# A change to a kernel

A Trainium2 kernel in Tile. Each change is traced through the code before it is run; then its result is given, and at the end why.

## The inputs

From the reference program:

~~~python
D_MODEL = 1024
BATCH = 1
SEQ = 1024
DEPTH = 1
GRID_W = 64
CTX_LEN = 256
GLA_HEADS = 4
GLA_DK = 64
GLA_DV = 128
GLA_WIDTH = GLA_HEADS * GLA_DV
GATE_RANK = 16
GATE_NORMALIZER = 16.0
CHUNK = 64
POOL_WINDOWS = (2, 4, 8, 16)
POOL_GROUP = 128
POOL_WIDTH = POOL_GROUP * len(POOL_WINDOWS)
MIX_WIDTH = GLA_WIDTH + POOL_WIDTH
Q_COLS = GLA_HEADS * GLA_DK
K_COLS = GLA_HEADS * GLA_DK
V_COLS = GLA_WIDTH
G_COLS = GLA_WIDTH
A_COLS = 2 * GATE_RANK
P_COLS = POOL_WIDTH
OFF_K = Q_COLS
OFF_V = OFF_K + K_COLS
OFF_G = OFF_V + V_COLS
OFF_A = OFF_G + G_COLS
OFF_P = OFF_A + A_COLS
IN_COLS = OFF_P + P_COLS
N_GROUPS = 4
EXPERTS_PER_GROUP = 8
N_EXPERTS = N_GROUPS * EXPERTS_PER_GROUP
TOP_K_INNER = 2
D_EXPERT = 256
EPS = 1e-6
kernel_name = "hybrid_gla_pool_hmoe_prefix_dit"
_drawn_inputs = setup_inputs
def setup_inputs(seed: int = 0) -> dict:
    key = jax.random.key(seed)
    ks = jax.random.split(key, 24)
    f32 = jnp.float32
    def nrm(k, shape, s):
        return jax.random.normal(k, shape, f32) * s
    D = D_MODEL
    return {
        "x": nrm(ks[0], (BATCH, SEQ, D), 1.0),
        "c": nrm(ks[1], (BATCH, D), 1.0),
        "ctx": nrm(ks[2], (BATCH, CTX_LEN, D), 1.0),
        "c_ctx": nrm(ks[3], (D,), 1.0),
        "w_ada": nrm(ks[4], (DEPTH, D, 6 * D), D ** -0.5),
        "b_ada": nrm(ks[5], (DEPTH, 6 * D), 0.02),
        "norm1_g": 1.0 + nrm(ks[6], (DEPTH, D), 0.02),
        "w_in": nrm(ks[7], (DEPTH, D, IN_COLS), D ** -0.5),
        "w_decay": nrm(ks[8], (DEPTH, 2, GATE_RANK, GLA_HEADS * GLA_DK), GATE_RANK ** -0.5),
        "b_decay": nrm(ks[9], (DEPTH, 2, GLA_HEADS * GLA_DK), 0.1),
        "gla_norm_g": 1.0 + nrm(ks[10], (DEPTH, GLA_DV), 0.02),
        "w_pool": nrm(ks[11], (DEPTH, len(POOL_WINDOWS), POOL_GROUP, POOL_GROUP), POOL_GROUP ** -0.5),
        "pool_scale": 1.0 + nrm(ks[12], (DEPTH, POOL_WIDTH), 0.02),
        "w_out": nrm(ks[13], (DEPTH, MIX_WIDTH, D), MIX_WIDTH ** -0.5),
        "norm2_g": 1.0 + nrm(ks[14], (DEPTH, D), 0.02),
        "w_router_group": nrm(ks[15], (DEPTH, D, N_GROUPS), D ** -0.5),
        "w_router_expert": nrm(ks[16], (DEPTH, D, N_EXPERTS), D ** -0.5),
        "w_expert_in": nrm(ks[17], (DEPTH, N_EXPERTS, D, 2 * D_EXPERT), D ** -0.5),
        "w_expert_out": nrm(ks[18], (DEPTH, N_EXPERTS, D_EXPERT, D), D_EXPERT ** -0.5),
        "final_norm_g": 1.0 + nrm(ks[19], (D,), 0.02),
    }
def setup_inputs(seed=0):
    import zlib
    import numpy as np
    out = dict(_drawn_inputs(seed))
    spreads = {}
    factors = {}
    for name, (base, spread) in spreads.items():
        noise = np.random.default_rng([zlib.crc32(name.encode()), seed]).standard_normal(out[name].shape)
        drawn = base * np.exp(spread * noise) if base else spread * noise
        out[name] = __import__('jax').numpy.asarray(drawn.astype(out[name].dtype))
    for name, factor in factors.items():
        out[name] = (out[name] * factor).astype(out[name].dtype)
    return out
~~~

## The kernel

This version passes the check below. Parts that the changes do not touch are left out, as marked.

~~~python
import itertools
from contextlib import ExitStack
import concourse.bass as bass
import concourse.tile as tile
from concourse import mybir
from concourse.bass import ds
from concourse._compat import with_exitstack
F32 = mybir.dt.float32
F32R = mybir.dt.float32r
BF = mybir.dt.bfloat16
I32 = mybir.dt.int32
U32 = mybir.dt.uint32
AF = mybir.ActivationFunctionType
OP = mybir.AluOpType
AX = mybir.AxisListType
PSUM = bass.MemoryType.PSUM
DRAM = bass.MemoryType.DRAM
P = 128
D = 1024
NT = 8
NCT = 2
H = 4
E = 32
EPS = 1e-6
# ... lines 25 to 40 stand in the diff
BIG = 1.0e6
O_ID, O_MF, O_MB, O_CF, O_CB, O_DM, O_LE = (128 * j for j in range(7))
O_IND = 896
O_S2 = 898
O_TRI = 900
O_IO = 1028
O_I8 = 1156
O_TOK = 1164
O_RK = 1165
O_CP = O_RK + E
O_X = O_CP + E
O_TH = O_X + NX
O_TL = O_TH + NT
N_CST = O_TL + 1
def constants():
    import numpy as np
    s = np.arange(P)[:, None]
    t = np.arange(P)[None, :]
    c = np.zeros((P, N_CST), np.float32)
    half = P // 2
    c[:, O_ID:O_ID + P] = s == t
    c[:, O_MF:O_MF + P] = ((s <= t).astype(np.float32) - (s < half)) / 16.0
    c[:, O_MB:O_MB + P] = ((s >= t).astype(np.float32) - (s >= half)) / 16.0
    c[:, O_CF:O_CF + P] = (s > t) / 16.0
    c[:, O_CB:O_CB + P] = (s < t) / 16.0
    c[:, O_DM:O_DM + P] = 1.0 + (s == t)
    c[:, O_LE:O_LE + P] = s <= t
    c[:, O_IO:O_IO + P] = t
    c[:, O_TRI:O_TRI + P] = s < t
    c[:half, O_IND] = 1.0 / 16.0
    c[half:, O_IND + 1] = 1.0 / 16.0
    for j in range(4):
        c[32 * j, O_S2] = 1.0
        c[32 * j + 1, O_S2 + 1] = 1.0
    c[:, O_I8:O_I8 + 8] = np.arange(8)[None, :] - 1000.0
    c[:, O_TOK] = np.arange(P) + 1.0
    c[:, O_RK:O_RK + E] = PLACES
    c[:, O_CP:O_CP + E] = [CAPS[r] for r in PLACES]
    c[:, O_X:O_X + NX] = np.arange(NX)[None, :]
    c[:, O_TH:O_TH + NT] = 4 * np.arange(NT)[None, :] + s // 32
    c[:, O_TL] = np.arange(P) % 32
    inv = np.zeros((4, 16, 64), np.float32)
    for g, w in enumerate((2, 4, 8, 16)):
        lo = w // 2
        hi = w - 1 - lo
        cnt = []
        for n in (16, 64):
            i = np.arange(n)
            cnt.append(np.clip(i + hi + 1, 0, n) - np.clip(i - lo, 0, n))
        inv[g] = 1.0 / (cnt[0][:, None] * cnt[1][None, :]).astype(np.float32)
    return c, inv.reshape(4, 1024)
def row_bcast(ap_row, n, parts=P):
    return bass.AP(tensor=ap_row.tensor, offset=ap_row.offset, ap=[[0, parts], [1, n]])
@with_exitstack
def hybrid_layer(ctx, tc, x, c, ctx_in, c_ctx, w_ada, b_ada, norm1_g, w_in, w_decay, b_decay, gla_norm_g,
                 w_pool, pool_scale, w_out, norm2_g, w_rg, w_re, w_e_in, w_e_out, final_g, cst_d, inv_d, out):
    nc = tc.nc
    ve, sc, gp, te, sy = nc.vector, nc.scalar, nc.gpsimd, nc.tensor, nc.sync
    x = x[0]
    ctx_in = ctx_in[0]
    w_ada = w_ada[0]
    b_ada = b_ada[0]
    w_in = w_in[0]
    w_out = w_out[0]
    w_e_in = w_e_in[0]
    w_e_out = w_e_out[0]
    out = out[0]
    const = ctx.enter_context(tc.tile_pool(name="const", bufs=1))
    dram = ctx.enter_context(tc.tile_pool(name="scratch", bufs=1, space=DRAM))
    kvb_d = [dram.tile([P, 1280], F32, name=f"kvb_d{i}") for i in range(NT)]
    g_d = [dram.tile([P, 512], F32, name=f"g_d{i}") for i in range(NT)]
    mod_d = dram.tile([4096], F32, name="mod_d")
    h2_d = dram.tile([D, D], F32, name="h2_d")
    x2_d = dram.tile([D, D], F32, name="x2_d")
    tab_d = dram.tile([P, NX, 4], I32, name="tab_d")
    ident = const.tile([P, P], F32, name="ident")
# ... lines 117 to 126 left out
    rowp = phr.enter_context(tc.tile_pool(name="rowp", bufs=1, side="right"))
# ... lines 128 to 147 left out
    def split(hi, lo, src, en=ve):
        sc.activation(hi, src, AF.Copy)
        en.tensor_tensor(lo, src, hi.bitcast(F32), OP.subtract)
    ps = ctx.enter_context(tc.tile_pool(name="ps", bufs=1, space=PSUM))
    turn = {}
    def bank(*banks):
        turn[banks] = (turn.get(banks, -1) + 1) % len(banks)
        b = banks[turn[banks]]
        return ps.tile([P, 512], F32, name=f"bank{b}", tag=f"bank{b}")
# ... lines 157 to 160 left out
    def spread(dst, vec, k0):
        for j in range(4):
            te.matmul(dst[:, j * P:(j + 1) * P], lhsT=ident[0:8, k0 + j:k0 + j + 1].to_broadcast([8, P]), rhs=vec,
# ... lines 164 to 173 left out
    def load_split(pool, cols, tag, kper=2, w=w_in, bufs=4):
        n = sum(b - a for a, b in cols)
        his, los = [], []
        def step(kk):
# ... lines 178 to 184 left out
            hi = pool.tile([P, kper, n], F32R, name=tag + "h", tag=tag + "h", bufs=bufs)
            lo = pool.tile([P, kper, n], F32R, name=tag + "l", tag=tag + "l", bufs=bufs)
            split(hi, lo, raw)
            for j in range(kper):
                his.append(hi[:, j])
                los.append(lo[:, j])
# ... lines 191 to 203 left out
    def ada_row(b, g, k):
# ... lines 205 to 210 left out
        wt = rowp.tile([P, D], F32, name="wat", bufs=3)
        sy.dma_start(wt, w_ada[k * P:(k + 1) * P, D * g:D * (g + 1)])
        for j in range(4):
            te.matmul(acc[32 * j:32 * j + 32, 0:256], lhsT=cT[:, k, :], rhs=wt[:, 256 * j:256 * (j + 1)],
# ... lines 215 to 218 left out
    with tc.tile_pool(name="pp", bufs=2) as pp, \
# ... lines 220 to 234 left out
        def x_T(i, tags):
            xs = xts[i]
            for b in range(2):
                pt = bank(tags[(2 * i + b) % len(tags)])
                for j in range(4):
                    k = 4 * b + j
                    te.transpose(pt[:, j * P:(j + 1) * P], xs[:, k * P:(k + 1) * P], ident)
# ... lines 242 to 247 left out
        def ada_load(kp):
# ... lines 249 to 251 left out
            for kk in range(2):
                for s in range(2):
# ... lines 254 to 258 left out
                    wa[kp].append(t)
# ... lines 260 to 279 left out
        def wp_split(kp):
            hi = pp.tile([P, 2, 512], F32R, name="wph", bufs=4)
            lo = pp.tile([P, 2, 512], F32R, name="wpl", bufs=4)
            split(hi, lo, wraw[kp])
            for j in range(2):
                wph[2 * kp + j] = hi[:, j]
                wpl[2 * kp + j] = lo[:, j]
        def affine(en, k, lo, hi, t):
            en.tensor_scalar(hall[:, k, lo:hi], hall[:, k, lo:hi], Acol[:, t, k:k + 1], Scol[:, t, k:k + 1],
# ... lines 289 to 297 left out
        def pool_mm(acc, half, k, gs):
            hh, hl = ph_[half, k]
            for g in gs:
                cs = slice(g * P, (g + 1) * P)
                te.matmul(acc[g], lhsT=wph[k][:, cs], rhs=hh, start=(k == 0), stop=False)
                te.matmul(acc[g], lhsT=wpl[k][:, cs], rhs=hh, start=False, stop=False)
            for g in gs:
                cs = slice(g * P, (g + 1) * P)
# ... lines 306 to 314 left out
        sy.dma_start(ident, cst_d[:, 0:P])
# ... lines 316 to 327 left out
        te.transpose(pc[:, 0:16], cc, ident[:16, :16])
        te.transpose(pc[:, 16:44], vec, ident[:28, :28])
        ve.tensor_copy(cT[:, :, 0:2], pc[:, 0:16].rearrange("p (t k) -> p k t", t=2))
        ve.tensor_copy(vcol, pc[:, 16:44])
        ve.tensor_scalar(sccol, sccol, 1.0, None, op0=OP.add)
# ... lines 333 to 431 left out
    def pool_group(g):
        w = (2, 4, 8, 16)[g]
        lo = w // 2
# ... lines 435 to 440 left out
        gp.memset(cur[:, :, 0:lo], 0.0)
        gp.memset(cur[:, :, lo + 64:], 0.0)
        gp.tensor_copy(cur[:, :, lo:lo + 64], src.rearrange("p (r c) -> p r c", c=64))
        bufs = [b, a]
        d = 1
        while d < w:
# ... lines 447 to 451 left out
            else:
                nr = 16 + w
                r = bufs[0][:, 0:nr * 64].rearrange("p (r c) -> p r c", c=64)
                gp.memset(r[:, 0:lo], 0.0)
                gp.memset(r[:, lo + 16:], 0.0)
                gp.tensor_tensor(r[:, lo:lo + 16], cur[:, :, 0:64], cur[:, :, d:d + 64], OP.add)
# ... lines 458 to 515 left out
    def state_step(lo, n, i, prev, last):
        q = slice(lo, lo + 64)
# ... lines 518 to 525 left out
    with tc.tile_pool(name="kv", bufs=2) as kv:
# ... lines 527 to 537 left out
        def decay_in(n):
# ... lines 539 to 544 left out
            te.transpose(pa[0:33, 0:P], aext, ident)
# ... lines 546 to 652 left out
    iota, i8, tok0, places, caps, xnum, tokh, tokl = (csl[:, o - O_IO:o - O_IO + n] for o, n in
                                          ((O_IO, P), (O_I8, 8), (O_TOK, 1), (O_RK, E), (O_CP, E), (O_X, NX), (O_TH, NT), (O_TL, 1)))
# ... lines 655 to 657 left out
    def logit_part(src):
        pt = bank(6, 4, 5)
        for j in range(4):
            te.transpose(pt[:, j * P:(j + 1) * P], src[:, j * P:(j + 1) * P], ident)
# ... lines 662 to 667 left out
    def out_proj(i, w):
# ... lines 669 to 672 left out
        (gp if i and w is not wo else ve).tensor_tensor(hl, src, hh.bitcast(F32), OP.subtract)
        return bank(2) if w is wo else bank(0, 2), (hh, hl)
    with tc.tile_pool(name="qp", bufs=2) as qp:
# ... lines 676 to 685 left out
        def router_cols():
            pt = bank(6, 4, 5)
            te.transpose(pt[:, 0:24], rows, ident[:24, :24])
# ... lines 689 to 715 left out
        def qk_T(i):
# ... lines 717 to 719 left out
            for dst, src in ((s["q"], s["qb"]), (s["k"], s["kb"])):
                pt = bank(6, 4, 5)
                for h in range(H):
                    te.transpose(pt[:, h * P:(h + 1) * P], src[:, h * P:(h + 1) * P], ident)
                if src is s["qb"]:
                    sc.activation(dst, pt, AF.Copy)
                else:
                    ve.tensor_copy(dst, pt)
        def scores(i):
            s = at[i]
            pf, pbk = bank(0), bank(1)
            for d, dst in ((1, pbk), (0, pf)):
                for h in range(H):
                    te.matmul(dst[:, h * P:(h + 1) * P], lhsT=s["k"][64 * d:64 * d + 64, h * P:(h + 1) * P],
                              rhs=s["q"][64 * d:64 * d + 64, h * P:(h + 1) * P], start=True, stop=True)
            am = s["a"] = qp.tile([P, H, P], F32, name="am", bufs=1)
            sc.activation(am.rearrange("p h t -> p (h t)"), pbk, AF.Copy)
            ve.copy_predicated(am, mle[:, None, :].to_broadcast([P, H, P]), pf.rearrange("p (h t) -> p h t", h=H))
            (ve if i < 2 else gp).tensor_tensor(am, am, dmask[:, None, :].to_broadcast([P, H, P]), OP.mult)
        def mix_heads(i):
            s = at[i]
            po = bank(7)
            for h in range(H):
                hsl = slice(h * P, (h + 1) * P)
                te.matmul(po[:, hsl], lhsT=s["q"][:, hsl], rhs=dS[:, i, h], start=True, stop=False)
                te.matmul(po[:, hsl], lhsT=s["a"][:, h], rhs=s["v"][h], start=False, stop=True)
            og = s["o"] = qp.tile([P, H, P], F32, name="og", bufs=1)
            sc.activation(og.rearrange("p h t -> p (h t)"), po, AF.Square)
            ss = qp.tile([P, H], F32, name="oss")
            ve.tensor_reduce(ss, og, AX.X, OP.add)
            rms_rstd(ss, ss, H, float(P))
            ve.tensor_tensor(og, po.rearrange("p (h t) -> p h t", h=H), ss[:, :, None].to_broadcast([P, H, P]), OP.mult)
            (ve if i < 2 else gp).tensor_tensor(og, og, s["g"].rearrange("p (h t) -> p h t", h=H), OP.mult)
        def mix_out(i):
            pt = bank(6, 4, 5)
            for h in range(H):
                te.transpose(pt[:, h * P:(h + 1) * P], at[i]["o"][:, h], ident)
            sc.activation(mix[:, i, 0:4], pt.rearrange("p (h t) -> p h t", h=H), AF.Copy)
        def out0(i):
            ts_ = slice(i * P, (i + 1) * P)
            xr = qp.tile([P, 512], F32, name="xr")
            sy.dma_start(xr, x[ts_, 0:512])
            po, hs = out_proj(i, wo)
            tokproj(po, hs, wo)
            x2 = at[i]["x2"] = qp.tile([P, 512], F32, name="x2h")
            ve.tensor_tensor(x2, po, gta[:, 0:512], OP.mult)
            ve.tensor_tensor(x2, x2, xr, OP.add)
            sy.dma_start(x2_d[ts_, 0:512], x2)
            sc.activation(xr, x2, AF.Square, accum_out=ss0[:, i:i + 1])
        def logit0(i):
            pt = logit_part(at[i]["x2"])
            xT = qp.tile([P, 4, P], F32, name="xT")
            sc.activation(xT, pt.rearrange("p (j t) -> p j t", j=4), AF.Copy)
            at[i]["xT"] = xT
        def logit0_mm(i):
            sc.activation(lga[:, i], logit_mm(0, at[i]["xT"]), AF.Copy)
        with tc.manual_schedule(engines={mybir.EngineType.PE}):
            qk_rows(0)
            router_cols()
            for half in range(2):
                pool_mix(half)
            router_bias()
            stages = ((mix_out, 3), (mix_heads, 2), (scores, 1), (qk_T, 0), (logit0_mm, 6), (logit0, 5), (out0, 4))
            for n in range(NT + 6):
                if n + 1 < NT:
                    qk_rows(n + 1)
                if n < 4:
                    wo_steps[n]()
                if n == 3:
                    sc.dma_start(gta, row_bcast(mod_d[0:D], D))
                if n == 6:
                    sc.dma_start(shm, row_bcast(mod_d[D:2 * D], D))
                    sc.dma_start(scm, row_bcast(mod_d[2 * D:3 * D], D))
                    for b in range(2):
                        ns = slice(b * 512, (b + 1) * 512)
                        n2b = qp.tile([P, 512], F32, name="xr")
                        sc.dma_start(n2b, row_bcast(norm2_g[0, ns], 512))
                        ve.scalar_tensor_tensor(scm[:, ns], scm[:, ns], 1.0, n2b, op0=OP.add, op1=OP.mult)
                for stage, lag in stages:
                    if 0 <= n - lag < NT:
                        stage(n - lag)
    phs.close()
# ... lines 802 to 808 stand in the diff
    nxm = late.tile([P, 1], I32, name="nxm")
    one = late
    w1p = ctx.enter_context(tc.tile_pool(name="w1p", bufs=1, side="right"))
    ohall = one.tile([P, NT, 2, E], F32, name="ohall")
    ohb = one.tile([P, NT, E], BF, name="ohb")
    wgt = one.tile([P, NT, 2], F32, name="wgt")
    posall = one.tile([P, NT, 2], F32, name="posall")
    tok = one.tile([P, NT], F32, name="tok")
    rst = one.tile([P, NT], F32, name="rst")
    for i in range(NT):
        gp.tensor_scalar(tok[:, i:i + 1], tok0, i * P - 1 - BIG, None, op0=OP.add)
    ph2 = ExitStack()
    op = ph2.enter_context(tc.tile_pool(name="op", bufs=2))
    rt = ph2.enter_context(tc.tile_pool(name="rt", bufs=1))
    x2b = [op.tile([P, D], F32, name=f"x2b{j}", bufs=1) for j in range(3)]
    h2b = [op.tile([P, D], F32, name=f"h2b{j}", bufs=1) for j in range(2)]
    xTb = [op.tile([P, 4, P], F32, name=f"xTb{j}", bufs=1) for j in range(2)]
    tsum = bank(7)[:, 0:6 * E]
    iota_b = one.tile([P, P], BF, name="iota_b")
    gp.tensor_copy(iota_b, iota)
    tot = one.tile([P, E], BF, name="tot")
    def first(t, val, top, n):
        for i in range(val.shape[1]):
            ve.scalar_tensor_tensor(t[:, i], val[:, i], top[:, i], i8[:, 0:n], op0=OP.is_ge, op1=OP.mult)
    def route(a, b):
        m = b - a
        rs = slice(a, b)
        def tl(name, *shape):
            return rt.tile([P, m, *shape], F32, name=name, tag=name)
        lg = lga[:, rs]
        gm = tl("gm", 1)
        ve.tensor_reduce(gm[:, :, 0], lg[:, :, 0:4], AX.X, OP.max)
        G = tl("G", 4)
        first(G, lg[:, :, 0:4], gm, 4)
        mn = tl("mn", 2)
        ve.tensor_reduce(mn[:, :, 0], G, AX.X, OP.min)
        ve.tensor_tensor(G, i8[:, None, 0:4].to_broadcast([P, m, 4]), mn[:, :, 0:1].to_broadcast([P, m, 4]), OP.is_equal)
        gsel = tl("gsel", 4, 8)
        ve.tensor_tensor(gsel, lg[:, :, 4:36].rearrange("p i (g e) -> p i g e", g=4),
                         G[:, :, :, None].to_broadcast([P, m, 4, 8]), OP.mult)
        s8 = tl("s8", 8)
        ve.tensor_reduce(s8, gsel.rearrange("p i g e -> p i e g"), AX.X, OP.add)
        top = tl("top", 8)
        for i in range(m):
            ve.max(top[:, i], s8[:, i])
        yield
        O = tl("O", 2, 8)
        for ch in range(2):
            first(O[:, :, ch], s8, top[:, :, ch:ch + 1], 8)
        ve.tensor_reduce(mn[:, :, 0], O[:, :, 0], AX.X, OP.min)
        for i in range(m):
            ve.scalar_tensor_tensor(O[:, i, 1], O[:, i, 1], mn[:, i, 0:1], O[:, i, 1], op0=OP.not_equal, op1=OP.mult)
        ve.tensor_reduce(mn[:, :, 1], O[:, :, 1], AX.X, OP.min)
        yield
        for ch in range(2):
            ve.tensor_tensor(O[:, :, ch], i8[:, None, :].to_broadcast([P, m, 8]),
                             mn[:, :, ch:ch + 1].to_broadcast([P, m, 8]), OP.is_equal)
        for ch in range(2):
            ve.tensor_tensor(ohall[:, rs, ch].rearrange("p i (g e) -> p i g e", g=4),
                             G[:, :, :, None].to_broadcast([P, m, 4, 8]),
                             O[:, :, ch][:, :, None, :].to_broadcast([P, m, 4, 8]), OP.mult)
        ve.tensor_tensor(ohb[:, rs], ohall[:, rs, 0], ohall[:, rs, 1], OP.add)
        yield
        eg = tl("eg", 4)
        ve.tensor_tensor(eg, lg[:, :, 0:4], gm.to_broadcast([P, m, 4]), OP.subtract)
        e2 = tl("e2", 1)
        ve.tensor_tensor(e2, top[:, :, 1:2], top[:, :, 0:1], OP.subtract)
        sc.activation(eg, eg, AF.Exp)
        sc.activation(e2, e2, AF.Exp)
        den = tl("den", 1)
        ve.tensor_reduce(den[:, :, 0], eg, AX.X, OP.add)
        ve.scalar_tensor_tensor(den, e2, 1.0, den, op0=OP.add, op1=OP.mult)
        ve.reciprocal(wgt[:, rs, 0:1], den)
        ve.tensor_tensor(wgt[:, rs, 1:2], wgt[:, rs, 0:1], e2, OP.mult)
    def total(a):
# ... lines 884 to 897 left out
    def place(a, b, pc):
        m = b - a
        rs = slice(a, b)
# ... lines 901 to 915 left out
    def weights(a, b, V):
        rest = rt.tile([P, b - a, 2], F32, name="rest", tag="rest")
        part = rt.tile([P, b - a, 2, 3], BF, name="part", tag="part")
        gp.tensor_copy(part[:, :, :, 0], wgt[:, a:b])
        gp.tensor_tensor(rest, wgt[:, a:b], part[:, :, :, 0], OP.subtract)
        gp.tensor_copy(part[:, :, :, 1], rest)
        gp.tensor_tensor(rest, rest, part[:, :, :, 1], OP.subtract)
        gp.tensor_copy(part[:, :, :, 2], rest)
        for k in range(3):
            gp.tensor_tensor(V[:, :, :, 3 + k], ohall[:, a:b],
                             part[:, :, :, k:k + 1].to_broadcast([P, b - a, 2, E]), OP.mult)
    def finish_idx(ix, tokens):
        ve.tensor_scalar(ix, tokens, BIG, None, op0=OP.add)
# ... lines 929 to 956 left out
    def out1_in(i):
        ts_ = slice(i * P, (i + 1) * P)
# ... lines 959 to 983 left out
        pt = logit_part(x2b[i % 3][:, 512:])
# ... lines 985 to 988 left out
    with tc.manual_schedule(engines={mybir.EngineType.PE, mybir.EngineType.DVE}):
# ... lines 990 to 1024 left out
        i = NT - 1
        next(rB)
        logit1(i)
        pcum = counts(3, 5)
        SB = place(3, 5, pcum)
        total(5)
        next(rB, None)
        VB = values(3, 5)
        weights(3, 5, VB)
        out1_h2(i)
        logit1_mm(i)
        next(rC)
        tables(tsum, VB, SB, 0, 6, start=False)
        tab = rt.tile([P, 6, E], F32, name="tab_ab")
        sc.activation(tab, tsum.rearrange("p (a e) -> p a e", e=E), AF.Copy)
        next(rC)
        next(rC)
        pcum = counts(5, 8)
        VC = values(5, 8)
        t1, t2 = (rt.tile([P, NS], F32, name=f"tab_{j}") for j in range(2))
        ve.scalar_tensor_tensor(t1, tab[:, 0, ND:], 32.0, tab[:, 1, ND:], op0=OP.mult, op1=OP.add)
        ve.scalar_tensor_tensor(t2, tab[:, 2, ND:], -BIG, t1, op0=OP.mult, op1=OP.add)
        SC = place(5, 8, pcum)
        pd = bank(0, 2)[:, 0:3 * NS]
        tables(pd, VC, SC, 0, 3, e0=ND)
        ve.scalar_tensor_tensor(t2, pd[:, 2 * NS:], -BIG, t2, op0=OP.mult, op1=OP.add)
        ve.scalar_tensor_tensor(t2, pd[:, 0:NS], 32.0, t2, op0=OP.mult, op1=OP.add)
        ve.scalar_tensor_tensor(idx[:, 0:NS], pd[:, NS:2 * NS], BIG, t2, op0=OP.add, op1=OP.add)
        pf = bank(0, 2)
        tfin = one.tile([P, 2, E], F32, name="tfin")
        tables(pf[:, 0:3 * E], VC, SC, 0, 3)
        ve.tensor_tensor(tab[:, 0:3], tab[:, 0:3], pf[:, 0:3 * E].rearrange("p (a e) -> p a e", e=E), OP.add)
        ve.scalar_tensor_tensor(tfin[:, 0], tab[:, 0], 32.0, tab[:, 1], op0=OP.mult, op1=OP.add)
        ve.scalar_tensor_tensor(tfin[:, 0], tab[:, 2], -BIG, tfin[:, 0], op0=OP.mult, op1=OP.add)
        cnt = one.tile([P, E], F32, name="cnt")
        ve.tensor_copy(cnt, pcum[:, 3])
        next(rC, None)
        weights(5, 8, VC)
        pf = bank(7)
        tables(pf[:, 0:3 * E], VC, SC, 3, 6)
        ve.tensor_tensor(tab[:, 3:], tab[:, 3:], pf[:, 0:3 * E].rearrange("p (a e) -> p a e", e=E), OP.add)
        ve.tensor_tensor(tfin[:, 1], tab[:, 4], tab[:, 5], OP.add)
        ve.tensor_tensor(tfin[:, 1], tfin[:, 1], tab[:, 3], OP.add)
    ph2.close()
    ph3 = ExitStack()
    mo = ph3.enter_context(tc.tile_pool(name="mo", bufs=2))
    slabs += [slab(wop, tag, 4) for tag in ("woh", "wol") for j in range(4)]
    gtm = mo.tile([P, D], F32, name="gtm", bufs=1)
    gm8 = row_vec(late, "gm8", mod_d[3 * D:4 * D])
    fg8 = row_vec(late, "fg8", final_g)
    xbufs = hslab[0:NXB]
    slabs += [slab(mo, f"wz{j}") for j in range(N_W2)]
    ecol = iota[:, 0:E]
    rank = one.tile([E, 1], F32, name="rank")
    M = one.tile([E, E], F32, name="M")
    eid = one.tile([1, E], I32, name="eid")
    def expert_order():
        key = one.tile([E, E], F32, name="key")
        t = one.tile([E, E], F32, name="key_t")
        col = one.tile([E, 1], F32, name="key_c")
        ve.scalar_tensor_tensor(key, cnt[0:E], float(E), ecol[0:E], op0=OP.mult, op1=OP.add)
        ve.tensor_scalar(key[:, ND:], ecol[0:E, ND:], -float(E), None, op0=OP.add)
        ve.tensor_tensor(t, key, ident[0:E, 0:E], OP.mult)
        ve.tensor_reduce(col, t, AX.X, OP.add)
        ve.tensor_scalar(t, key, col, None, op0=OP.is_lt)
        ve.tensor_reduce(rank, t, AX.X, OP.add)
        ve.tensor_scalar(M, places[0:E], rank, None, op0=OP.is_equal)
    def order_tables():
        pe = bank(0, 2, 1)
        te.matmul(pe[0:1, 0:E], lhsT=tok0[0:E], rhs=M, start=True, stop=True)
        ve.tensor_scalar(eid, pe[0:1, 0:E], -1.0, None, op0=OP.add)
        pt = bank(7)
        for a in range(2):
            te.transpose(pt[0:E, a * P:(a + 1) * P], tfin[:, a], ident)
        tT = mo.tile([E, 2, P], F32, name="tT", bufs=1)
# ... lines 1100 to 1114 stand in the diff
            if j % 4 == 0:
                yield
            ve.scalar_tensor_tensor(dst, src, float(P * j), dst, op0=OP.is_gt, op1=OP.add)
    def extra_blocks():
        ones_e = one.tile([E, P], F32, name="ones_e")
        gp.memset(ones_e, 1.0)
        zer = one.tile([P, E], F32, name="zer")
        gp.memset(zer, 0.0)
        dg = one.tile([E, 3, E], F32, name="dg")
        cap = one.tile([E, 1], F32, name="cap")
        ve.tensor_tensor(dg[:, 0], M, caps[0:E], OP.mult)
        ve.tensor_reduce(cap, dg[:, 0], AX.X, OP.add)
        yield
        ve.tensor_scalar(dg[:, 0], ident[0:E, 0:E], cap, None, op0=OP.mult)
        ve.tensor_scalar(dg[:, 1], ident[0:E, 0:E], rank, None, op0=OP.mult)
        pt = bank(7)
        te.matmul(pt[:, 0:2 * E], lhsT=ones_e, rhs=dg[:, 0:2].rearrange("p a e -> p (a e)"), start=True, stop=True)
        yield
        er = one.tile([P, 3, E], F32, name="er")
        ve.tensor_copy(er[:, 0:2], pt[:, 0:2 * E].rearrange("p (a e) -> p a e", a=2))
        over = one.tile([P, E], F32, name="over")
        nx = one.tile([P, E], F32, name="nx")
        incl = over
        ve.tensor_tensor(over, cnt, er[:, 0], OP.subtract)
        yield from excess(nx, over)
        yield
        ve.tensor_tensor_scan(incl, nx, zer, 0.0, op0=OP.add, op1=OP.add)
        ve.tensor_tensor(er[:, 2], incl, nx, OP.subtract)
        ve.tensor_scalar(incl, incl, float(NDB), None, op0=OP.add)
        ve.tensor_copy(nxm, incl[:, E - 1:E])
        yield
        ve.tensor_tensor(dg[:, 0], incl[0:E], ident[0:E, 0:E], OP.mult)
        ve.tensor_reduce(cap, dg[:, 0], AX.X, OP.add)
        yield
        ve.tensor_scalar(dg[:, 0, 0:NX], xnum[0:E], cap, None, op0=OP.is_ge)
        pt = bank(7)
        te.matmul(pt[:, 0:NX], lhsT=ones_e, rhs=dg[:, 0, 0:NX], start=True, stop=True)
        obt = mo.tile([P, NT * 2, E], F32, name="obt", bufs=1)
        oh = ohall.rearrange("p i c e -> p (i c) e")
        pr = one.tile([P, 3, NT * 2], F32, name="pr")
        for n in range(3):
            ve.tensor_tensor(obt, oh, er[:, n][:, None, :].to_broadcast([P, NT * 2, E]), OP.mult)
            yield
            if n == 0:
                ve.tensor_scalar(eid_x, pt[:, 0:NX], float(E - 1), None, op0=OP.min)
            ve.tensor_reduce(pr[:, n], obt, AX.X, OP.add)
        pcap, prk, poff = (pr[:, n] for n in range(3))
        pf_ = posall.rearrange("p i c -> p (i c)")
        q, tm, fl, slot, sec = (one.tile([P, NT * 2], F32, name=f"xq{j}") for j in range(5))
        xb = q
        ve.tensor_tensor(q, pf_, pcap, OP.subtract)
        ve.tensor_scalar(tm, q, 1.0, None, op0=OP.add)
        yield from excess(fl, tm)
        yield
        ve.tensor_scalar(tm, fl, 0.5, None, op0=OP.is_lt)
        ve.scalar_tensor_tensor(sec, pf_, P - 0.5, tm, op0=OP.is_gt, op1=OP.mult)
        ve.tensor_scalar(tm, fl, 0.5, None, op0=OP.is_gt)
        yield
        ve.tensor_tensor(poff, poff, fl, OP.add)
        ve.scalar_tensor_tensor(poff, poff, float(NDB - 1 + 100), tm, op0=OP.add, op1=OP.mult)
        yield
        ve.tensor_scalar(fl, fl, float(-P), float(P), op0=OP.mult, op1=OP.add)
        ve.tensor_tensor(q, q, fl, OP.add)
        ve.tensor_tensor(q, q, tm, OP.mult)
        ve.scalar_tensor_tensor(slot, pf_, float(-P), sec, op0=OP.add, op1=OP.mult)
        ve.tensor_tensor(slot, slot, q, OP.add)
        ve.scalar_tensor_tensor(prk, prk, float(100 - (E - NDB)), sec, op0=OP.add, op1=OP.mult)
        ve.scalar_tensor_tensor(xb, poff, -100.0, prk, op0=OP.add, op1=OP.add)
        yield
        px = bank(7)
        for i in range(0, NT, 2):
            ox = mo.tile([P, 4, NX], F32, name="ox", bufs=1)
            ve.tensor_tensor(ox, xnum[:, None, :].to_broadcast([P, 4, NX]),
                             xb[:, 2 * i:2 * i + 4, None].to_broadcast([P, 4, NX]), OP.is_equal)
            V = mo.tile([P, 4, 2, NX], F32, name="Vx", bufs=1)
            ve.tensor_tensor(V[:, :, 1], ox, wgt[:, i:i + 2].rearrange("p i c -> p (i c)")[:, :, None]
                             .to_broadcast([P, 4, NX]), OP.mult)
            for j in range(2):
                ve.tensor_scalar(V[:, 2 * j:2 * j + 2, 0], ox[:, 2 * j:2 * j + 2], tok[:, i + j:i + j + 1], None,
                                 op0=OP.mult)
            yield
            for j in range(4):
                n = 2 * i + j
                S = mo.tile([P, P], F32, name="Sx")
                ve.tensor_scalar(S, iota, slot[:, n:n + 1], None, op0=OP.is_equal)
                te.matmul(px[:, 0:2 * NX], lhsT=S, rhs=V[:, j].rearrange("p a e -> p (a e)"), start=(n == 0),
                          stop=(n == NT * 2 - 1))
                if j % 2:
                    yield
        tfx = mo.tile([P, 2 * NX], F32, name="tfx", bufs=1)
# ... lines 1205 to 1210 stand in the diff
        ve.tensor_copy(tab[:, :, 2].bitcast(F32), wtab_x)
        ve.tensor_copy(tab[:, :, 3], eid_x)
        sy.dma_start(tab_d, tab)
    nblk = [0]
    class Block:
        def __init__(self, parts, wt):
            self.parts = [(ev, pre, bass.IndirectOffsetOnAxis(ap=ix[0:hi - lo].bitcast(U32), axis=0), slice(lo, hi))
                          for ev, pre, ix, lo, hi in parts]
            self.m = m = parts[-1][4]
            self.wt = wt[0:m]
        def gather(self):
            self.xg = xbufs[nblk[0] % NXB][0:self.m]
            nblk[0] += 1
            for ev, pre, ix, q in self.parts:
                gp.indirect_dma_start(out=self.xg[q], out_offset=None, in_=h2_d, in_offset=ix, bounds_check=D - 1,
                                      oob_is_err=False)
        def weights(self, j):
            for ev, pre, ix, q in self.parts:
                if j not in pre:
                    if callable(ev):
                        if "e" not in pre:
# ... lines 1232 to 1237 stand in the diff
            self.xT = wst.tile([P, 8, P], F32, name="hh", bufs=2)[:, :, 0:m]
            for b in range(2):
                pt = bank(6, 4)[:, 0:4 * m]
                for j in range(4):
                    k = 4 * b + j
                    te.transpose(pt[:, j * m:(j + 1) * m], self.xg[:, k * P:(k + 1) * P], ident[0:m, 0:m])
                pt = pt.rearrange("p (j t) -> p j t", j=4)
                if b:
                    ve.tensor_copy(self.xT[:, 4:8], pt)
                else:
                    sc.activation(self.xT[:, 0:4], pt, AF.Copy)
        def w1(self, kk):
            if kk == 0:
                self.ph = bank(5, 3)
            ws = list(self.weights(kk))
            for j in range(2):
                k = 2 * kk + j
                for w, q in ws:
                    te.matmul(self.ph[q], lhsT=self.xT[:, k, q], rhs=w[:, j * 512:(j + 1) * 512], start=(k == 0),
                              stop=(k == 7))
        def gate(self):
            m = self.m
            ga = self.ga = mo.tile([P, 256], F32, name="ga")[0:m]
            sc.activation(ga, self.ph[0:m, 0:256], AF.Silu)
            ve.tensor_tensor(ga, ga, self.ph[0:m, 256:512], OP.mult)
        def gate_T(self):
            m = self.m
            pt = bank(6, 4)[:, 0:2 * m]
            for j in range(2):
                te.transpose(pt[:, j * m:(j + 1) * m], self.ga[:, j * P:(j + 1) * P], ident[0:m, 0:m])
            self.gT = mo.tile([P, 2, P], F32, name="gT")[:, :, 0:m]
            sc.activation(self.gT, pt.rearrange("p (j t) -> p j t", j=2), AF.Copy)
        def products2(self):
            m = self.m
            py = [bank(0, 2, 1) for n in range(2)]
            for j in range(2):
                ws = list(self.weights(4 + j))
                for n in range(2):
                    for w, q in ws:
                        te.matmul(py[n][q], lhsT=self.gT[:, j, q], rhs=w[:, n * 512:(n + 1) * 512], start=(j == 0),
                                  stop=(j == 1))
            y = mo.tile([P, D], F32, name="y")[0:m]
            for n in range(2):
                ns = slice(n * 512, (n + 1) * 512)
                ve.scalar_tensor_tensor(y[:, ns], py[n][0:m], self.wt, gtm[0:m, ns], op0=OP.mult, op1=OP.mult)
            return y
        def w2(self):
            y = self.products2()
            for ev, pre, ix, q in self.parts:
                gp.indirect_dma_start(out=x2_d, out_offset=ix, in_=y[q], in_offset=None, bounds_check=D - 1,
                                      oob_is_err=False, compute_op=OP.add)
        def gather_x2(self):
            (ev, pre, ix, q), = self.parts
            self.x2 = next_slab()[0:self.m]
            gp.indirect_dma_start(out=self.x2, out_offset=None, in_=x2_d, in_offset=ix, bounds_check=D - 1,
                                  oob_is_err=False)
        def w2_sum(self):
            y = self.y = self.products2()
            (ev, pre, ix, q), = self.parts
            ve.tensor_tensor(y, y, self.x2, OP.add)
        def w2_out(self):
            (ev, pre, ix, q), = self.parts
            y = self.y
            final_norm(self.x2, y, self.x2)
            gp.indirect_dma_start(out=out, out_offset=ix, in_=self.x2, in_offset=None, bounds_check=D - 1,
                                  oob_is_err=False)
            gp.indirect_dma_start(out=x2_d, out_offset=ix, in_=y, in_offset=None, bounds_check=D - 1, oob_is_err=False)
    def final_norm(dst, src, junk):
        m = src.shape[0]
        ss = mo.tile([P, 1], F32, name="ss3")[0:m]
        sc.activation(junk, src, AF.Square, accum_out=ss)
        ve.tensor_scalar(ss, ss, 1.0 / D, EPS, op0=OP.mult, op1=OP.add)
        gp.tensor_tensor(ss, ss, mhalf[0:m, 0:1], OP.pow)
        ve.scalar_tensor_tensor(dst, src, ss, fgb[0:m], op0=OP.mult, op1=OP.mult)
    def part(c, lo):
# ... lines 1313 to 1343 stand in the diff
    def rows():
        next(row_order).rows()
        gather()
    with tc.manual_schedule(engines={mybir.EngineType.PE}):
        for _ in range(NXB):
            gather()
        expert_order()
        next(row_order).rows()
        for n in range(-1, len(units) - 1):
            u, v, w = (units[n + k] if 0 <= n + k < len(units) else [] for k in range(3))
            for kk in range(2):
                for b in v:
                    b.w1(kk)
            for b in u:
                b.gate_T()
            if n < 0:
                order_tables()
                gather()
                for h in range(2):
                    pt = bank(0, 2, 1)
                    spread(pt, gm8, 4 * h)
                    sc.activation(gtm[:, h * 512:(h + 1) * 512], pt, AF.Copy)
            final = n == len(units) - 2
            if final:
                for b in u:
                    b.w2()
                last, = v
                for j in range(2, 6):
                    list(last.weights(j))
                last.gather_x2()
                fgb = next_slab()
                for h in range(2):
                    pt = bank(0, 2, 1)
                    spread(pt, fg8, 4 * h)
                    sc.activation(fgb[:, h * 512:(h + 1) * 512], pt, AF.Copy)
                y1 = [next_slab() for i in range(NT)]
                jk = next_slab()
                for i in range(NT):
                    sy.dma_start(y1[i], x2_d[i * P:(i + 1) * P])
            for b in v:
                b.w1(2)
            if n >= 1:
                next(extra, None)
            todo = len(w)
            if todo and len(v) == 1:
                rows()
                todo -= 1
            for b in v:
                b.w1(3)
                if todo:
                    rows()
                    todo -= 1
            for b in v:
                b.gate()
            if n >= 1:
                next(extra, None)
            if final:
                for b in v:
                    b.gate_T()
                    b.w2_sum()
                for i in range(NT):
                    final_norm(y1[i], y1[i], jk)
                    sy.dma_start(out[i * P:(i + 1) * P], y1[i])
                last.w2_out()
                break
            for b in u:
                b.w2()
            if n >= 1:
                next(extra, None)
    nxv = nc.values_load(nxm[0:1, 0:1], min_val=NDB, max_val=NX)
    with tc.For_i(NDB, nxv) as n:
        row = mo.tile([P, 4], I32, name="row")
        sy.dma_start(row, tab_d[:, ds(n, 1), :].rearrange("p a f -> p (a f)"))
        ev = sy.value_load(row[0:1, 1:2], min_val=0, max_val=E - 1)
        b = Block([(ev, {}, row[:, 0:1], 0, P)], row[:, 2:3].bitcast(F32))
# ... lines 1419 to 1435 left out
def kernel(**inputs):
# ... lines 1437 to 1445 left out
    for name, a in named:
        arrays[f"in_{name}_dram"] = a
        args.append(nc.dram_tensor(f"in_{name}_dram", a.shape, _mybir.dt.from_np(a.dtype), kind="ExternalInput").ap())
    for i, (shape, dtype) in enumerate(_OUTS):
        dt = _mybir.dt.from_np(_np.dtype(dtype))
        args.append(nc.dram_tensor(f"out_{i}_dram", shape, dt, kind="ExternalOutput").ap())
# ... lines 1452 to 1455 left out
~~~

## The check

Each version is built for the chip and then run in the instruction-level simulator with its race detector on. The run must end, and the outputs must be finite and agree with the reference within bounds. A version can fail by a data race, a semaphore race, a deadlock, NaN or inf, wrong values, a read of memory that it has not written, or a refusal by the build. The simulator fills memory that was never written with NaN and refuses most reads of bytes that still belong to an earlier tile. Tile gives a tile its slot at its first write; tiles of one tag take their slots in the order in which the code first writes them, while other ready work may be reordered; a deadlock over slots is found when the kernel is built.

## Change 1, to the kernel above

~~~diff
--- before.py
+++ after.py
@@ -25,16 +25,21 @@
 NX = 28
 NS = 6
 ND = E - NS
-NP = NS // 2
-N3 = 2
-NQ = N3 + 4
-NU = NP + NQ + ND - 2 * NQ - N3
-CAPS = [64] * NS + [32] * 5 + [48] * 3 + [64] * 6 + [80] * 2 + [96] * 3 + [128] * 5 + [256] * 2
+NP, NA, NQ, NG = NS // 2, 4, 5, 5
+C_X = NS
+C_A = C_X + NA
+C_B = C_A + NA
+C_C = C_B + NQ
+C_S = C_C + NQ
+C_D = C_S + NG
+C_Y = C_D + 2
+U_A, U_C, U_S, U_D = NP, NP + NA, NP + NA + NQ, NP + NA + NQ + NG
+U_Y = U_D + 2
+CAPS = [64] * NS + [32] * 5 + [48] * 5 + [64] * 5 + [80] + [96] * 3 + [112] * 2 + [128] * 3 + [P + 32, P + 64]
+PLACES = [*range(NS), *range(NS, NS + 4), *range(NS + 15, NS + 19), *range(NS + 5, NS + 10),
+          *range(NS + 14, NS + 9, -1), *range(NS + 19, E), NS + 4]
+ORDER = [0, 1, 2, 13, 3, 14, 7, 15, 4, 8, 17, 18, 16, 5, 9, 6, 10, 11, 12]
 NDB = 2
-C_B, C_A, C_1 = NS + N3, NS + N3 + NQ, NS + N3 + 2 * NQ
-PLACES = [*range(NS), *range(NS + 1, NS + 2 * N3, 2), *range(NS, NS + 2 * N3, 2), *range(NS + 2 * N3, C_A),
-          *range(C_1 - 1, C_A - 1, -1), *range(C_1, E)]
-ORDER = [*range(NP), 10, 11, 5, 13, 6, 19, 14, 7, 15, 20, 8, 3, 4, 16, 17, 18, 12, 9]
 N_W1 = 8
 N_W2 = 3
 NXB = 3
@@ -802,7 +807,7 @@
     phe.close()
     late = ctx.enter_context(tc.tile_pool(name="late", bufs=1, side="right"))
     idx = late.tile([P, E], I32, name="idx")
-    wtab = late.tile([P, NU], F32, name="wtab")
+    wtab = late.tile([P, U_Y + 1], F32, name="wtab")
     idx_x = late.tile([P, NX], I32, name="idx_x")
     wtab_x = late.tile([P, NX], F32, name="wtab_x")
     eid_x = late.tile([P, NX], I32, name="eid_x")
@@ -1100,15 +1105,14 @@
         ve.tensor_copy(tT, pt[0:E, 0:2 * P].rearrange("p (a n) -> p a n", a=2))
         pt = bank(0, 2, 1)
         te.matmul(pt[:, 0:ND], lhsT=tT[:, 0], rhs=M[:, NS:], start=True, stop=True)
-        w = pt[:, ND:ND + NU]
-        te.matmul(w[0:64, 0:NP], lhsT=tT[:, 1, 0:64], rhs=M[:, 0:NP], start=True, stop=True)
-        te.matmul(w[64:P, 0:NP], lhsT=tT[:, 1, 0:64], rhs=M[:, NP:NS], start=True, stop=True)
-        te.matmul(w[0:64, NP:], lhsT=tT[:, 1, 0:64], rhs=M[:, C_A:], start=True, stop=True)
-        te.matmul(w[64:P, NP:NP + NQ], lhsT=tT[:, 1, 0:64], rhs=M[:, C_B:C_A], start=True, stop=True)
-        te.matmul(w[96:P, NP:NP + N3], lhsT=tT[:, 1, 0:32], rhs=M[:, NS:C_B], start=True, stop=True)
-        te.matmul(w[64:P, NP + NQ:], lhsT=tT[:, 1, 64:P], rhs=M[:, C_1:], start=True, stop=True)
+        w = pt[:, ND:ND + U_Y + 1]
+        for lo, hi, u, c, n in ((0, 64, 0, 0, NP), (64, P, 0, NP, NP), (0, 96, U_A, C_A, NA), (96, P, U_A, C_X, NA),
+                                (0, 64, U_C, C_C, NQ), (64, P, U_C, C_B, NQ), (0, P, U_S, C_S, NG + 2),
+                                (96, P, U_Y, C_Y, 1)):
+            te.matmul(w[lo:hi, u:u + n], lhsT=tT[:, 1, 0:hi - lo], rhs=M[:, c:c + n], start=True, stop=True)
         finish_idx(idx[:, NS:], pt[:, 0:ND])
-        ve.tensor_copy(wtab, w)
+        ve.tensor_copy(wtab[:, 0:U_Y], w[:, 0:U_Y])
+        ve.tensor_copy(wtab[96:P, U_Y:], w[96:P, U_Y:])
     def excess(dst, src):
         ve.tensor_scalar(dst, src, 0.0, None, op0=OP.is_gt)
         for j in range(1, 8):
@@ -1205,6 +1209,10 @@
         ve.tensor_copy(tfx, px[:, 0:2 * NX])
         finish_idx(idx_x, tfx[:, 0:NX])
         ve.tensor_copy(wtab_x, tfx[:, NX:])
+        pt = bank(7)
+        te.matmul(pt[64:96, 0:1], lhsT=ident[:, 0:32], rhs=tfx[:, NX:NX + 1], start=True, stop=True)
+        ve.tensor_copy(wtab[64:96, U_Y:], pt[64:96, 0:1])
+        ve.tensor_copy(wtab[0:64, U_Y:], tfx[0:64, NX + 1:NX + 2])
         tab = one.tile([P, NX, 4], I32, name="tab")
         ve.tensor_copy(tab[:, :, 0], idx_x)
         ve.tensor_copy(tab[:, :, 1], eid_x)
@@ -1232,6 +1240,11 @@
                             pre["e"] = ev()
                         ev = pre["e"]
                     pre[j] = expert_slab(ev, j)
+                if q.stop == P - 48:
+                    q = slice(0, 96)
+                if len(self.parts) > 1 and q.stop - q.start > 64:
+                    yield pre[j], slice(q.start, q.start + 64)
+                    q = slice(q.start + 64, q.stop)
                 yield pre[j], q
         def rows(self):
             m = self.m
@@ -1313,31 +1326,28 @@
         ev = ND + c if c < NS else lambda: sy.value_load(eid[0:1, c:c + 1], min_val=0, max_val=E - 1)
         return ev, {}, idx[:, c:c + 1], lo, lo + min(CAPS[PLACES[c]], P)
     extra = extra_blocks()
-    units = []
-    second = set()
-    for u in ORDER:
-        wt = wtab[:, u:u + 1]
-        if u < NP + NQ:
-            k = u - NP
-            parts = [part(u, 0), part(u + NP, 64)] if k < 0 else [part(C_A + k, 0), part(C_B + k, 64)]
-            if 0 <= k < N3:
-                parts.append(part(NS + k, 96))
-            units.append([Block(parts, wt)])
-            continue
-        c = C_1 + u - NP - NQ
-        p = part(c, 0)
-        units.append([Block([p], wt)])
-        if CAPS[PLACES[c]] > P:
-            s = PLACES[c] - (E - NDB)
-            b = Block([(*p[0:2], idx_x[:, s:s + 1], 0, CAPS[PLACES[c]] - P)], wtab_x[:, s:s + 1])
-            units[-1].append(b)
-            second.add(b)
+    top = [part(C_D + j, 0) for j in range(2)]
+    merged = Block([(*top[1][0:2], idx_x[:, 1:2], 0, 64), (*top[0][0:2], idx_x[:, 0:1], 64, 96), part(C_Y, 96)],
+                   wtab[:, U_Y:])
+    def unit(u):
+        if u < U_A:
+            parts = [part(u, 0), part(u + NP, 64)]
+        elif u < U_C:
+            parts = [part(C_A + u - U_A, 0), part(C_X + u - U_A, 96)]
+        elif u < U_S:
+            parts = [part(C_C + u - U_C, 0), part(C_B + u - U_C, 64)]
+        elif u < U_D:
+            parts = [part(C_S + u - U_S, 0)]
+        else:
+            parts = [top[u - U_D]]
+        return [Block(parts, wtab[:, u:u + 1])] + [merged] * (u == U_D + 1)
+    units = [unit(u) for u in ORDER]
     blocks = [b for u in units for b in u]
     row_order, gather_order = iter(blocks), iter(blocks)
     def gather():
         b = next(gather_order, None)
         if b:
-            if b in second:
+            if b is merged:
                 for _ in extra:
                     pass
             b.gather()
~~~

### Trace

1. The hunks in order, without judgement.
- Constants: new `NA`, `NG`, `C_*`, `U_*`, `CAPS`, `PLACES`, `ORDER`; `N3`, `NU`, `C_1` go.
- `wtab` becomes `[P, U_Y + 1]`.
- `order_tables`: eight matmuls into columns `ND..` of one bank, then two copies into `wtab`.
- End of `extra_blocks`: a new `bank(7)` tile, one matmul, two `wtab` copies.
- `Block.weights`: a slice widened from 80 to 96, and a split of slices above 64 rows.
- Units: `top`, `merged`, `unit(u)`; the drain of `extra` now keys on `merged`.

2. Constants by hand. `NS`=6, `ND`=26, so `C_X`=6, `C_A`=10, `C_B`=14, `C_C`=19, `C_S`=24, `C_D`=29, `C_Y`=31; `U_A`=3, `U_C`=7, `U_S`=12, `U_D`=17, `U_Y`=19. `CAPS` has 6+5+5+5+1+3+2+3+2 = 32 entries: ranks 0-5 are 64, 6-10 are 32, 11-15 are 48, 16-20 are 64, 21 is 80, 22-24 are 96, 25-26 are 112, 27-29 are 128, 30 is 160, 31 is 192. `PLACES` reads 0-5, 6-9, 21-24, 11-15, 20 down to 16, 25-31, 10: a permutation of 32. Places by group: `C_X` cap 32, `C_A` 80/96/96/96, `C_B` 48, `C_C` 64, `C_S` 112/112/128/128/128, `C_D` 160/192, `C_Y` 32. `ORDER` holds 0..18 once each, which is 19 units. The first six places remain the fixed experts that `ND + c if c < NS` expects.

3. `order_tables`: is every copied PSUM element written? Columns 0-2 get rows 0-64 and 64-128; 3-6 get 0-96 and 96-128; 7-11 get 0-64 and 64-128; 12-18 (`NG + 2`=7, from `C_S`=24 to 30) get all rows; column 19 gets only 96-128. The copies read `w[:, 0:U_Y]` and `w[96:P, U_Y:]`, exactly that area. `w` ends at column 26+20=46 of 512. Weights come from `tT[:, 1, 0:hi - lo]`, hence each expert's slots start at 0, as its part does. Output starts are 0, 64 and 96, legal column tiles, with K=32 at partition 0 throughout, so there is one row tile. Each matmul has `start=True, stop=True`; the Trainium skill (PSUM page) says that `first_mm` clears bits and not data, so later clears in the bank do no harm.

4. The hole in unit 3. `part(C_A, 0)` is rows 0-80 and `part(C_X, 96)` is 96-128, with m=128. Would `ph` rows 80-96 be read unwritten by `gate`? `if q.stop == P - 48` catches 80 and widens to 0-96; then `yield pre[j], slice(q.start, q.start + 64)` and 64-96 follow. All 128 rows of `ph` and `py` are written. No other part ends at 80: the other stops are 32-row parts at 128, then 96, 64, 112 and 128.

5. What do `xT` columns 80-96 hold in that block? `xg` rows 80-96 are not gathered. Block 4 in `ORDER` uses `xbufs[1]`, whose earlier user, block 1, issued gathers over 0-64 and 64-128. The buffer is one persistent slab, so the rows belong to the same tile. Rows whose index is out of bounds keep the slab's old content; the first three blocks, units 0-2, are the same as before, and the slab's initial content lies in lines left out. Results in rows 80-96 never leave: `w2` scatters `y[q]` for 0-80 and 96-128.

6. Accumulation with split slices. Within one bank the split slices and their partner are 0-64, 64-96, 96-128: quadrants {0,1}, {2}, {3}, disjoint; 64-112 beside 0-64 covers {2,3}. Each `start=(k == 0)` clears only its own quadrants, so the interleaved groups do not erase one another. In `merged` the slices are 0-64, 64-96, 96-128, likewise disjoint.

7. `merged` weights. Wanted: rows 0-64 are rank 31 slots 128-191, rows 64-96 are rank 30 slots 128-159. `prk` plus `100 - (E - NDB)` gives block 0 for rank 30 and 1 for rank 31, and places 29 and 30 hold ranks 30 and 31, so `idx_x[:, 1:2]` for `top[1]` and `idx_x[:, 0:1]` for `top[0]` agree. For weights, `lhsT=ident[:, 0:32]` with `rhs=tfx[:, NX:NX + 1]` gives out[i]=tfx[i, NX] at partition 64+i: column 0, rank 30. `tfx[0:64, NX + 1:NX + 2]` is column 1. With 96-128 from step 3, all 128 rows of the column have a writer.

8. Are those writers earlier than the read? `if b is merged: for _ in extra: pass` runs the generator to its end before `merged.gather`, which precedes its `w2`, where `self.wt` is read. In program order all writes come first, and Tile orders from program order.

9. The new `bank(7)` tile: does its slot wait on something later? Its predecessor `px` is read only by `ve.tensor_copy(tfx, px...)`, emitted earlier. The new matmul needs `tfx`, whose inputs are earlier PE work. It has K=128, M=32 at column 64, N=1, all F32; DVE reads PSUM 64-96 and writes SBUF 64-96. No cycle.

10. Sharing `pre` across units: do `top[0]`'s slabs survive until `merged` uses them? Unit 17 is at index 10 and unit 18 with `merged` at 11. Count slabs from `top[0]`'s j=0 as number 0: its w1 takes 0-3, unit 8's `w2` takes 4-7, then unit 18 and `C_Y` alternate 8-15. `merged.w1(3)` reads number 3 after number 15 is taken: 13 slabs needed. For `w2`: `top[0]` takes 16-17, unit 16's w1 18-21, unit 18's 22-23, `C_Y` 24-25; a window of at most 9.

11. Is there such a number? `next_slab` is left out, but the printed lists add 8 (`woh`, `wol`) and 3 (`wz`) to an earlier list. The final step also takes four weight slabs, `x2`, `fgb` and eight `y1` before `b.w1(2)` reads the first of them: 14 distinct slabs if one rotation serves all. The 13 fit on that reading.

12. Does `merged` find each slab loaded? In w1, unit 18 precedes it in `v`, and `top[0]` loaded one step earlier. In w2, `b.w2()` of unit 17 ends the previous step, and unit 18's precedes `merged`'s. `C_Y` loads through its own lambda, with `c` bound per `part` call.

13. Rotation of `hh` (2 buffers) and `ph` (banks 5, 3). With v=[17], w=[18, merged]: `rows()` for 18 beside 17, then `w1(3)` of 17, then `rows()` for `merged`. With v=[18, merged], w=[16]: `rows()` for 16 follows `w1(3)` of 18, whose slot is then free. The two `ph` banks go to 18 and `merged` after 17's `gate`. No order on PE waits on itself.

14. Last unit: 12 is `U_S`, one part of cap 112, so `(ev, pre, ix, q), = self.parts` and `last, = v` unpack. `len(self.parts) > 1` is false there, so its slice stays whole. The unit before, 11, has two parts and uses `w2`, which loops over parts.

15. Overflow beyond the smaller caps: `cap` is taken from `caps` through `M`, and positions at or past it go to the dynamic blocks from `NDB`=2; the same `CAPS` bounds `part`. Both sides agree, so no token is lost or doubled.

16. Weighing. No fault was met. The riskiest new access is `merged` reading `top[0]`'s weight slabs a unit later, closed by the count of 13 against at least 14, though the rotation itself is unprinted. The column `wtab[:, U_Y:]`, with its three writers, closes at the drain of `extra`. The forecast is a pass.

Verdict before the run: it passes the check (chance of passing: 86 in 100).

### Result

The version passed the check.

## Why change 1 passed

A near version read memory that it had not written, or went out of bounds:

~~~text
RuntimeError: Attempt to read data for psum tensor bank5_4966 (id: 270) accessed memory that's potentially conflicting with
  - bank5_4771 (line 161, id: 257)
~~~

From that version to this one:

~~~diff
--- before.py
+++ after.py
@@ -1241,4 +1241,6 @@
                         ev = pre["e"]
                     pre[j] = expert_slab(ev, j)
+                if q.stop == P - 48:
+                    q = slice(0, 96)
                 if len(self.parts) > 1 and q.stop - q.start > 64:
                     yield pre[j], slice(q.start, q.start + 64)
~~~

The place most easily broken is unit 3. `PLACES[C_A]` is rank 21 with cap 80, so its first part is rows 0-80 and its partner from `part(C_X + u - U_A, 96)` is rows 96-128. With m=128, `gate` reads `self.ph[0:m, 0:256]`, rows 80-96 included, and `products2` reads `py[n][0:m]`.

`if q.stop == P - 48:` with `q = slice(0, 96)` makes the matmuls write those 16 rows too. Their results go nowhere, since `w2` scatters `y[q]` by the parts' own rows. In units 4 to 6 the caps are 96 and leave no gap.

The near version lacks exactly these two lines. Its message names a read of `bank5_4966` that meets bytes of `bank5_4771`. `ph` comes from `bank(5, 3)`, and unit 3 is the fifth block of `ORDER`, which gives bank 5 if that turn starts with the first block. The reader is therefore likely unit 3's `gate`; the message names no instruction. The deciding rule is the check's own: the simulator refuses most reads of bytes that still belong to an earlier tile, and this was one. The widened slice then splits at 64, so its pieces cover quadrants {0,1} and {2} beside the partner's {3}, and by the Trainium skill's PSUM page one `first_mm` does not clear another's bits.

On a chip. No chip run of this version is shown, and a pass in the simulator leaves that open.

The trace in hindsight. The forecast was right. Step 4 decided it: it found the 80-96 gap and the line that fills it, which is the fault of the near run. Step 11 leaves out `jk = next_slab()`, a fifteenth slab taken before `b.w1(2)`; but `jk` is first written in `final_norm`, after `b.w1(3)`, so it could share the first weight slab and 14 stands as the least number of distinct slabs. The need of 13 from step 10 recounts correctly, so the margin stands. Steps 10 and 11 rested on the left-out `next_slab`, and step 5 left the slab's initial content open. The run settles, in the simulator, that this rotation and these rows caused no refused read and no NaN.

To carry over. When blocks with different row counts are packed into one PSUM tile that is later read as `[0:m]`, check for each pair that the matmul slices cover every row, gaps between parts included.
